# A change to a kernel

A Trainium2 kernel in raw Bass. Each change is traced through the code before it is run; then its result is given, and at the end why.

## The inputs

From the reference program:

~~~python
D_MODEL = 1024
BATCH = 1
SEQ = 2048
DEPTH = 1
GDN_HEADS = 4
GDN_DK = 128
GDN_DV = 128
CONV_K = 4
CHUNK = 64
ATTN_HEADS = 8
ATTN_DH = 64
DILATED_PAIRS = ((128, 1), (512, 4), (2048, 16))
QBLK = 128
NUM_BUCKETS = 32
REL_MAX_DIST = 2048
N_GROUPS = 4
EXPERTS_PER_GROUP = 8
N_EXPERTS = N_GROUPS * EXPERTS_PER_GROUP
TOP_K = 2
D_EXPERT = 256
MOE_BLK = 128
EPS = 1e-6
NEG_INF = -1e30
GDN_QK_W = GDN_HEADS * GDN_DK
GDN_V_W = GDN_HEADS * GDN_DV
ATTN_W = ATTN_HEADS * ATTN_DH
MIX_W = GDN_V_W + ATTN_W
GDN_CONV_W = 2 * GDN_QK_W + GDN_V_W
IN_COLS = GDN_CONV_W + GDN_V_W + 2 * GDN_HEADS + 3 * ATTN_W
kernel_name = "hybrid_gdn_dilated_attn_hmoe_block"
_drawn_inputs = setup_inputs
def setup_inputs(seed: int = 0) -> dict:
    key = jax.random.key(seed)
    ks = jax.random.split(key, 22)
    f32 = jnp.float32
    D = D_MODEL
    def nrm(k, shape, scale):
        return jax.random.normal(k, shape, f32) * scale
    dt = jnp.exp(jax.random.uniform(ks[8], (DEPTH, GDN_HEADS), f32, math.log(1e-3), math.log(1e-1)))
    return {
        "x": nrm(ks[0], (BATCH, SEQ, D), 1.0),
        "c": nrm(ks[1], (BATCH, D), 1.0),
        "w_ada": nrm(ks[2], (DEPTH, D, 6 * D), 0.5 * D ** -0.5),
        "b_ada": nrm(ks[3], (DEPTH, 6 * D), 0.02),
        "norm_mix": 1.0 + nrm(ks[4], (DEPTH, D), 0.02),
        "w_in": nrm(ks[5], (DEPTH, D, IN_COLS), D ** -0.5),
        "w_conv": nrm(ks[6], (DEPTH, CONV_K, GDN_CONV_W), CONV_K ** -0.5),
        "a_log": jnp.log(jax.random.uniform(ks[7], (DEPTH, GDN_HEADS), f32, 1.0, 16.0)),
        "dt_bias": dt + jnp.log(-jnp.expm1(-dt)),
        "gdn_norm": 1.0 + nrm(ks[9], (DEPTH, GDN_DV), 0.02),
        "attn_norm": 1.0 + nrm(ks[10], (DEPTH, ATTN_W), 0.02),
        "w_out": nrm(ks[11], (DEPTH, MIX_W, D), MIX_W ** -0.5),
        "rel_bias": nrm(ks[12], (NUM_BUCKETS, ATTN_HEADS), 0.5),
        "norm_ffn": 1.0 + nrm(ks[13], (DEPTH, D), 0.02),
        "w_router_group": nrm(ks[14], (DEPTH, D, N_GROUPS), D ** -0.5),
        "w_router_expert": nrm(ks[15], (DEPTH, D, N_EXPERTS), D ** -0.5),
        "w_gate": nrm(ks[16], (DEPTH, N_EXPERTS, D, D_EXPERT), D ** -0.5),
        "w_up": nrm(ks[17], (DEPTH, N_EXPERTS, D, D_EXPERT), D ** -0.5),
        "w_down": nrm(ks[18], (DEPTH, N_EXPERTS, D_EXPERT, D), D_EXPERT ** -0.5),
        "norm_final": 1.0 + nrm(ks[19], (D,), 0.02),
    }
def setup_inputs(seed=0):
    import zlib
    import numpy as np
    out = dict(_drawn_inputs(seed))
    spreads = {}
    factors = {'norm_mix': 3.374,
     'gdn_norm': 4.375,
     'attn_norm': 3.958,
     'norm_ffn': 2.683,
     'norm_final': 2.801}
    for name, (base, spread) in spreads.items():
        noise = np.random.default_rng([zlib.crc32(name.encode()), seed]).standard_normal(out[name].shape)
        drawn = base * np.exp(spread * noise) if base else spread * noise
        out[name] = __import__('jax').numpy.asarray(drawn.astype(out[name].dtype))
    for name, factor in factors.items():
        out[name] = (out[name] * factor).astype(out[name].dtype)
    return out
~~~

## The kernel

This version passes the check below. Parts that the changes do not touch are left out, as marked.

~~~python
import concourse.bass as bass
from concourse import mybir
from contextlib import ExitStack, contextmanager
F32 = mybir.dt.float32
I32 = mybir.dt.int32
U32 = mybir.dt.uint32
ALU = mybir.AluOpType
ACT = mybir.ActivationFunctionType
AX = mybir.AxisListType
P = 128
T = 2048
NT = T // P
D = 1024
KD = D // P
EPS = 1e-6
# ... lines 16 to 21 left out
AH = 8
DH = 64
AW = AH * DH
BR = ((1, 16), (4, 4), (16, 1))
NB = len(BR)
# ... lines 27 to 31 left out
UN = 4
# ... lines 33 to 35 left out
SB = 32
# ... lines 37 to 50 left out
WGU = KD * 2 * DE
WD = DE // P * D
def bucket_constants():
# ... lines 54 to 70 left out
    for n, (dil, _) in enumerate(BR):
# ... lines 72 to 80 left out
class Chain:
    def __init__(self, eng, sem):
        self.eng, self.sem, self.base, self.n = eng, sem, 0, 0
    def __call__(self, ins):
        self.n += 1
        ins.then_inc(self.sem, 1)
        self.eng.wait_ge(self.sem, self.base + self.n)
    @contextmanager
    def loop(self, times, per):
        start, self.n = self.base + self.n, 0
        with self.eng.Fori(0, times) as i:
            self.base = i * per + start
            yield i
            assert self.n == per, (self.n, per)
        self.base, self.n = start + times * per, 0
class Signal:
    def __init__(self, sem, step, credit):
        self.inc, self.step, self.credit = (sem, step), step, credit
    def n(self, n):
        return self.inc[0], n * self.step + self.credit * self.step
class Room:
    def __init__(self, nc, tag):
        self.nc, self.tag, self.ctx, self.all, self.sem_list = nc, tag, ExitStack(), [], []
    def __enter__(self):
        return self
    def __exit__(self, *a):
        self.ctx.close()
        if self.sem_list:
            self.nc.clear_and_free_semaphores(self.sem_list)
            self.nc.all_engine_barrier()
    def sb(self, name, shape, dt=F32):
        return self.ctx.enter_context(self.nc.sbuf_tensor(f"{self.tag}_{name}", shape, dt))
    def plain(self, name):
        self.sem_list.append(self.nc.alloc_semaphore(name=f"{self.tag}_{name}"))
        return self.sem_list[-1]
    def sig(self, name, step=1, credit=1):
        s = Signal(self.plain(name), step, credit)
        if credit:
            self.all.append(s)
        return s
    def sigs(self, name, n=2, step=1, credit=1):
        return [self.sig(f"{name}{k}", step, credit) for k in range(n)]
    def block(self):
        for s in self.all:
            self.nc.sync.sem_inc(s.inc[0], s.step * s.credit)
        return self.nc.Block()
def row_bc(ap, n, offset=0):
    return bass.AP(ap.tensor, ap.offset + offset, [[0, P], [1, n]])
# ... lines 129 to 134 left out
def condition_and_project(nc, m, a):
    HALVES = 2
    KH = KD // HALVES
    NW, NX = 3, 3
# ... lines 139 to 144 left out
    with Room(nc, "cp") as R:
# ... lines 146 to 156 left out
        junk = R.sb("junk", [P, D])
        eps = R.sb("eps", [P, 1])
        ss = R.sb("ss", [P, NX])
        ps = m.ps
        S = R.sigs
# ... lines 162 to 164 left out
        w_in, bb_in, x_in = S("w_in", NW, 16), S("bb_in", 2, 16), S("x_in", NX, 16)
        z_out, v_out = S("z_out", 2, 16), S("v_out", 2, 16)
        eps_set, w_used, acc_ready, sum_done, mod_ready, gain_ready = (R.sig(n) for n in ("eps_set", "w_used", "acc_ready", "sum_done", "mod_ready", "gain_ready"))
        std_ready, xg_ready, h_ready, tr_done, ht_ready = (R.sig(n) for n in ("std_ready", "xg_ready", "h_ready", "tr_done", "ht_ready"))
        a_done, b_done, c_done, za_ready, zb_ready, vb_ready, vc_ready, ba_ready = (R.sig(n) for n in ("a_done", "b_done", "c_done", "za_ready", "zb_ready", "vb_ready", "vc_ready", "ba_ready"))
        dve_self, act_self = R.plain("dve_self"), R.plain("act_self")
        gain, shift, gain2 = m.mod[:, D:2 * D], m.mod[:, 0:D], m.mod[:, 4 * D:5 * D]
# ... lines 172 to 177 left out
        with R.block() as block:
            @block.sync
            def _(sp):
# ... lines 181 to 188 left out
                def load_bias(n):
                    if n >= 2:
                        sp.wait_ge(*mod_ready.n(n - 1))
                    sp.dma_start(bb[:, n % 2, :], row_bc(a["b_ada"], BANK, n * BANK)).then_inc(*bb_in[n % 2].inc)
                def load_x(t):
                    if t >= NX:
                        sp.wait_ge(*xg_ready.n(t - NX + 1))
                    sp.dma_start(x[:, t % NX, :], a["x"][t]).then_inc(*x_in[t % NX].inc)
# ... lines 197 to 211 left out
                sp.dma_start(nrm[:, :], row_bc(a["norm_mix"], D)).then_inc(*nrm_in.inc)
# ... lines 213 to 223 left out
                sp.dma_start(nrm[:, :], row_bc(a["norm_ffn"], D)).then_inc(*nrm_in.inc)
# ... lines 225 to 239 left out
            @block.tensor
            def _(pe):
# ... lines 242 to 282 left out
            @block.scalar
            def _(act):
                link = Chain(act, act_self)
                def squares(t):
                    b = t % NX
                    act.wait_ge(*x_in[b].n(t // NX + 1))
                    if t >= NX:
                        act.wait_ge(*xg_ready.n(t - NX + 1))
                    link(nc.scalar.activation(junk[:, :], x[:, b, :], ACT.Square, accum_out=ss[:, b:b + 1]))
                    nc.scalar.activation(ss[:, b:b + 1], ss[:, b:b + 1], ACT.Sqrt, bias=eps[:, :], scale=1.0 / D).then_inc(*std_ready.inc)
# ... lines 293 to 296 left out
                act.wait_ge(*eps_set.n(1))
# ... lines 298 to 313 left out
            @block.vector
            def _(dve):
                link = Chain(dve, dve_self)
                V = nc.vector
                def weigh(n):
# ... lines 319 to 333 left out
                    if half == HALVES - 1 or n < HALVES * FIRST:
                        dve.sem_inc(*acc_ready.inc)
# ... lines 336 to 339 left out
                def make_h(t):
                    b, c = t % 2, t % NX
                    dve.wait_ge(*std_ready.n(t + 1))
                    link(V.reciprocal(ss[:, c:c + 1], ss[:, c:c + 1]))
                    dve.wait_ge(*x_in[c].n(t // NX + 1))
                    if t >= 2:
                        dve.wait_ge(*tr_done.n(t - 1))
                    V.scalar_tensor_tensor(h[:, b, :], x[:, c, :], ss[:, c:c + 1], gain, ALU.mult, ALU.mult).then_inc(*xg_ready.inc)
                    dve.wait_ge(*xg_ready.n(t + 1))
                    V.tensor_tensor(h[:, b, :], h[:, b, :], shift, ALU.add).then_inc(*h_ready.inc)
                V.memset(eps[:, :], EPS).then_inc(*eps_set.inc)
# ... lines 351 to 359 left out
                V.scalar_tensor_tensor(gain, gain, 1.0, nrm[:, :], ALU.add, ALU.mult).then_inc(*gain_ready.inc)
# ... lines 361 to 381 left out
def project_channels(nc, m, a):
# ... lines 383 to 392 left out
    with Room(nc, "pc") as R:
# ... lines 394 to 409 left out
        junk = late[:, SB * SB:2 * SB * SB].rearrange("p (b n) -> p b n", b=2)
# ... lines 411 to 426 left out
        S = R.sigs
# ... lines 428 to 442 left out
        dve_self, act_self, pool_self = R.plain("dve_self"), R.plain("act_self"), R.plain("pool_self")
# ... lines 444 to 467 left out
        with R.block() as block:
            @block.sync
            def _(sp):
# ... lines 471 to 589 left out
            @block.gpsimd
            def _(pool):
# ... lines 592 to 601 left out
                link = Chain(pool, pool_self)
# ... lines 603 to 634 left out
            @block.tensor
            def _(pe):
# ... lines 637 to 740 left out
            @block.scalar
            def _(act):
                link = Chain(act, act_self)
# ... lines 744 to 763 left out
                def decay(c):
# ... lines 765 to 769 left out
                    nc.scalar.activation(d1[:, b, :], d1[:, b, :], ACT.Exp, scale=-1.0).then_inc(*dec_ready.inc)
                    nc.scalar.activation(d2[:, b, :], d2[:, b, :], ACT.Exp).then_inc(*dec_ready.inc)
                def squares(c, n, bank, first, done, ready):
                    act.wait_ge(*done.n(c + 1))
                    act.wait_ge(*ready.n(c))
                    for h in range(GH):
                        ins = nc.scalar.activation(junk[:, n, hs(h)], ps[:, bank, hs(h)], ACT.Square, accum_out=m.ssq[:, c, first + h:first + h + 1])
# ... lines 777 to 783 left out
                act.dma_start(al[:, :], row_bc(a["a_log"], GH)).then_inc(*small_in.inc)
                act.dma_start(dtb[:, :], row_bc(a["dt_bias"], GH)).then_inc(*small_in.inc)
# ... lines 786 to 790 left out
                link(nc.scalar.activation(t[:, 0, :, :], t[:, 0, :, :], ACT.Exp, scale=-1.0))
                nc.scalar.activation(t[:, 1, :, :], t[:, 0, :, :], ACT.Ln, bias=1.0).then_inc(*sp_ready.inc)
# ... lines 793 to 818 left out
            @block.vector
            def _(dve):
                link = Chain(dve, dve_self)
# ... lines 822 to 927 left out
                def decayed_products(c):
# ... lines 929 to 933 left out
                    link(V.tensor_scalar(rk2[:, c, :], m.ssq[:, c, GH:], EPS, None, ALU.add))
# ... lines 935 to 988 left out
def deltanet(nc, m, a):
    with Room(nc, "gd") as R:
# ... lines 991 to 1000 left out
        gain = R.sb("gain", [P, P])
        eps = R.sb("eps", [P, 1])
        ps = m.ps
        Y, ZZ, ZT, KS, U, DS, O = 0, 1, 2, 3, 4, 5, 6
        S = R.sigs
        gain_in, later_in, zeroed, eps_set = R.sig("gain_in", 16), R.sig("later_in", 16), R.sig("zeroed"), R.sig("eps_set")
# ... lines 1007 to 1009 left out
        o_done, o_ready, osq_ready, std_ready, rstd_ready, y_out_ready = (R.sig(n) for n in ("o_done", "o_ready", "osq_ready", "std_ready", "rstd_ready", "y_out_ready"))
        nstd_ready, nrm_ready, vk_ready = R.sig("nstd_ready"), R.sig("nrm_ready"), R.sig("vk_ready")
        nrm = R.sb("nrm", [P, NT, 2 * GH])
        bias = m.bias[:, :].rearrange("p (n h k) -> p n h k", n=NB, h=AH)
        bias_in = R.sig("bias_in", 16)
        pool_self, dve_self = R.plain("pool_self"), R.plain("dve_self")
# ... lines 1016 to 1025 left out
        with R.block() as block:
            @block.sync
            def _(sp):
# ... lines 1029 to 1066 left out
                sp.dma_start(gain[:, :], row_bc(a["gdn_norm"], P)).then_inc(*gain_in.inc)
# ... lines 1068 to 1087 left out
            @block.gpsimd
            def _(pool):
                link = Chain(pool, pool_self)
                nc.gpsimd.memset(dz[1][:, :], 0.0).then_inc(*zeroed.inc)
                nc.gpsimd.memset(dzt[1][:, :], 0.0).then_inc(*zeroed.inc)
                pool.wait_ge(*gain_in.n(1))
                pool.wait_ge(*nrm_ready.n(1))
                def scaled_v(c):
                    b = c % 2
                    pool.wait_ge(*vb_in[b].n(c // 2 + 1))
                    nc.gpsimd.tensor_tensor(h4(vb[:, b, :]), h4(vb[:, b, :]), nrm[:, c, GH:].unsqueeze(2).to_broadcast([P, GH, P]), ALU.mult).then_inc(*vk_ready.inc)
                scaled_v(0)
                for c in range(NT):
                    b = c % 2
                    if c + 1 < NT:
                        scaled_v(c + 1)
                    pool.wait_ge(*o_ready.n(c + 1))
                    link(nc.gpsimd.tensor_tensor(h4(o[:, b, :]), h4(o[:, b, :]), gain[:, :].unsqueeze(1).to_broadcast([P, GH, P]), ALU.mult))
                    pool.wait_ge(*z_in[b].n(c // 2 + 1))
                    link(nc.gpsimd.tensor_tensor(o[:, b, :], o[:, b, :], z[:, b, :], ALU.mult))
                    pool.wait_ge(*rstd_ready.n(c + 1))
                    nc.gpsimd.tensor_tensor(h4(o[:, b, :]), h4(o[:, b, :]), st[:, b, :].unsqueeze(2).to_broadcast([P, GH, P]), ALU.mult).then_inc(*y_out_ready.inc)
            @block.tensor
            def _(pe):
# ... lines 1112 to 1147 left out
                def outputs(c):
# ... lines 1149 to 1155 left out
                    if c >= 2:
                        pe.wait_ge(*o_ready.n(c - 1))
# ... lines 1158 to 1175 left out
            @block.scalar
            def _(act):
                act.wait_ge(*eps_set.n(1))
                nc.scalar.activation(nrm[:, :, :], m.ssq[:, :, :], ACT.Sqrt, bias=eps[:, :]).then_inc(*nstd_ready.inc)
                act.wait_ge(*nrm_ready.n(2))
                for c in range(NT):
                    b = c % 2
                    if c in (4, 7, 10):
                        n = (c - 4) // 3
                        src = bass.AP(m.bias_d.tensor, n * AH * P * BIAS_W + P - 1, [[BIAS_W - 1, P], [P * BIAS_W, AH], [1, 2 * P]])
                        act.dma_start(bias[:, n, :, :], src).then_inc(*bias_in.inc)
                    act.wait_ge(*u_done.n(c + 1))
                    if c >= 2:
                        act.wait_ge(*ds_done.n(c - 1))
                        act.wait_ge(*o_done.n(c - 1))
                    nc.scalar.copy(u[:, b, :], ps[:, U, :]).then_inc(*u_ready.inc)
                    act.wait_ge(*o_done.n(c + 1))
                    if c >= 2:
                        act.wait_ge(*y_out_ready.n(c - 1))
                    act.wait_ge(*out[b].n(c // 2))
                    for h in range(GH):
                        ins = nc.scalar.activation(o2[:, hs(h)], ps[:, O + b, hs(h)], ACT.Square, scale=nrm[:, c, h:h + 1], accum_out=st[:, b, h:h + 1])
                    ins.then_inc(*osq_ready.inc)
                    nc.scalar.copy(o[:, b, :], ps[:, O + b, :]).then_inc(*o_ready.inc)
                    act.wait_ge(*osq_ready.n(c + 1))
                    nc.scalar.activation(st[:, b, :], st[:, b, :], ACT.Sqrt, bias=eps[:, :], scale=1.0 / P).then_inc(*std_ready.inc)
                act.wait_ge(*bias_in.n(NB))
            @block.vector
            def _(dve):
                nc.vector.memset(eps[:, :], EPS).then_inc(*eps_set.inc)
                nc.vector.memset(state[:, 0, :], 0.0).then_inc(*s_ready.inc)
                link = Chain(dve, dve_self)
# ... lines 1208 to 1264 left out
def attention(nc, m, a):
# ... lines 1266 to 1289 left out
    def numbers(unit):
        (u0, _, _, types, _), i, j = unit
# ... lines 1292 to 1294 left out
    def place(unit):
        (_, branch, _, _, first), i, j = unit
        return branch, BR[branch][0], first(i, j)
    with Room(nc, "at") as R:
        qk = m.qk
        bias = m.bias[:, :].rearrange("p (n h k) -> p n h k", n=NB, h=AH)
# ... lines 1301 to 1309 left out
        v_in, out = R.sigs("v_in", 2, 16), R.sigs("out", 2, 16)
        q_ready, k_ready, o_ready = R.sigs("q_ready"), R.sigs("k_ready"), R.sigs("o_ready")
        s_done, s_read, max_ready, p_ready = R.sigs("s_done", credit=3), R.sigs("s_read"), R.sigs("max_ready"), R.sigs("p_ready")
        pt_done, pt_ready, pv_done = R.sigs("pt_done", credit=2), R.sigs("pt_ready"), R.sigs("pv_done", credit=3)
        with R.block() as block:
            @block.sync
            def _(sp):
                for unit, prev in units(sp):
                    if unit:
                        b, n, n2 = numbers(unit)
                        branch, dil, first = place(unit)
                        sp.wait_ge(*pv_done[1].n(n2 - 2))
                        if first_key(unit) == 0:
                            src = bass.AP(m.v_d.tensor, (first - P * dil) * AW, [[dil * AW, P], [P * dil * AW, 2], [1, AW]])
                            sp.dma_start(v[:, b, :, :], src).then_inc(*v_in[b].inc)
                        else:
                            src = bass.AP(m.v_d.tensor, first * AW, [[dil * AW, P], [1, AW]])
                            sp.dma_start(v[:, b, 1, :], src).then_inc(*v_in[b].inc)
                    if not unit:
                        for b in range(2):
                            sp.wait_ge(*out[b].n(UNITS // 2 - 1))
                            sp.dma_start(m.my[:, b, 0:GW], m.y_d[b]).then_inc(*tile_in.inc)
                            sp.dma_start(m.mo[:, b, :, :], m.o_d[:, b, :, :].rearrange("n p w -> p n w")).then_inc(*tile_in.inc)
                    if prev:
                        b, n, n2 = numbers(prev)
                        branch, dil, first = place(prev)
                        OW = AW + 2 * AH
                        sp.wait_ge(*o_ready[b].n(n + 1))
                        dst = bass.AP(m.o_d.tensor, branch * T * OW + first * OW, [[dil * OW, P], [1, OW]])
                        sp.dma_start(dst, o[:, b, :]).then_inc(*out[b].inc)
                for b in range(2):
                    sp.wait_ge(*out[b].n(UNITS // 2))
                sp.wait_ge(*tile_in.n(4))
            @block.gpsimd
            def _(pool):
                for unit, prev in units(pool):
                    if unit:
                        b, n, n2 = numbers(unit)
                        lo = first_key(unit)
                        branch, dil, first = place(unit)
                        pool.wait_ge(*s_done[1].n(n2 - 2))
                        nc.gpsimd.tensor_copy(qb[:, b, :, :], qk[:, 0:STEPS, bass.DynSlice(first, P, step=dil)]).then_inc(*q_ready[b].inc)
                        nc.gpsimd.tensor_copy(kb[:, b, :, lo:], qk[:, STEPS:, bass.DynSlice(first - (P - lo) * dil, 2 * P - lo, step=dil)]).then_inc(*k_ready[b].inc)
            @block.tensor
            def _(pe):
# ... lines 1355 to 1374 left out
                def sums(unit, s):
                    b, n, n2 = numbers(unit)
                    e, c = s % 2, n2 + s // 2
                    if s == 0:
                        pe.wait_ge(*v_in[b].n(n + 1))
                        pe.wait_ge(*o_ready[b].n(n))
# ... lines 1381 to 1400 left out
            @block.vector
            def _(dve):
                for unit, prev in units(dve):
                    if unit:
                        b, n, n2 = numbers(unit)
                        lo = first_key(unit)
                        for s in range(STEPS):
                            e, c = s % 2, n2 + s // 2
                            dve.wait_ge(*s_done[e].n(c + 1))
                            dve.wait_ge(*pt_done[e].n(c - 1))
                            nc.vector.scalar_tensor_tensor(p[:, s, :, lo:], ps[:, 2 * e:2 * e + 2, lo:2 * P], DH ** -0.5, bias[:, unit[0][1], 2 * s:2 * s + 2, lo:], ALU.mult, ALU.add).then_inc(*s_read[e].inc)
                            dve.wait_ge(*s_read[e].n(c + 1))
                            nc.vector.tensor_reduce(low[:, b, 2 * s:2 * s + 2], p[:, s, :, lo:], AX.X, ALU.max, negate=True).then_inc(*max_ready[e].inc)
                    if prev:
                        b, n, n2 = numbers(prev)
                        dve.wait_ge(*pv_done[1].n(n2 + 2))
                        dve.wait_ge(*p_ready[1].n(n2 + 2))
                        dve.wait_ge(*out[b].n(n))
                        nc.vector.tensor_copy(o[:, b, AW:], low[:, b, :])
                        nc.vector.tensor_copy(o[:, b, 0:AW], ps[:, 6 + b, :]).then_inc(*o_ready[b].inc)
            @block.scalar
            def _(act):
# ... lines 1423 to 1430 left out
                act.dma_start(m.gain[:, :], row_bc(a["attn_norm"], AW)).then_inc(*later_in.inc)
                act.dma_start(m.wr[:, :, :], a["w_router"]).then_inc(*later_in.inc)
                act.dma_start(m.w_out[:, :, :], a["w_out"]).then_inc(*later_in.inc)
                for unit, prev in units(act):
                    for s in range(STEPS):
# ... lines 1436 to 1439 left out
                        if unit:
# ... lines 1441 to 1443 left out
                            for h in range(2):
                                at = 2 * s + h
                                ins = nc.scalar.activation(p[:, s, h, lo:], p[:, s, h, lo:], ACT.Exp, bias=low[:, b, at:at + 1], accum_out=low[:, b, at + AH:at + AH + 1])
# ... lines 1447 to 1454 left out
def mix_and_route(nc, m, a):
# ... lines 1456 to 1459 left out
    with Room(nc, "mo") as R:
        w, wr, gain = m.w_out, m.wr, m.gain
        eps = R.sb("eps", [P, 1])
        y, o = m.my, m.mo
        x, h, ht = (m.bias[:, n * 2 * D:(n + 1) * 2 * D].rearrange("p (b n) -> p b n", b=2) for n in range(3))
# ... lines 1465 to 1469 left out
        ss = R.sb("ss", [P, 2, 2])
        yt = R.sb("yt", [P, 2, KD, P])
        junk = R.sb("junk", [P, D])
# ... lines 1473 to 1500 left out
        S = R.sigs
        eps_set = R.sig("eps_set")
        tile_in, x_in = S("tile_in", 2, 16), S("x_in", 2, 16)
        diff_ready, exp_ready, sum_ready, sq_ready, y_ready = S("diff_ready"), S("exp_ready"), S("sum_ready"), S("sq_ready"), S("y_ready")
# ... lines 1505 to 1513 left out
        seen, seen_sp, slot_out, lists_in = R.plain("seen"), R.plain("seen_sp"), R.plain("slot_out"), R.plain("lists_in")
        dve_self, act_self = R.plain("dve_self"), R.plain("act_self")
# ... lines 1516 to 1540 left out
        with R.block() as block:
            @block.sync
            def _(sp):
# ... lines 1544 to 1548 left out
                def load_x(t, b, q):
                    sp.wait_ge(*x2_out[b].n(q))
                    sp.sem_inc(seen_sp, 1)
                    sp.wait_ge(*h_ready[b].n(q))
                    sp.dma_start(x[:, b, :], one(a["x"], t)).then_inc(*x_in[b].inc)
# ... lines 1554 to 1559 left out
                sp.dma_start(m.acc_d[NT], zero[:, :]).then_inc(*zero_out.inc)
# ... lines 1561 to 1568 left out
                for e in range(NWB):
                    sp.dma_start(m.big[:, e * WGU:(e + 1) * WGU].rearrange("p (k n) -> p k n", k=KD), one(a["w_gate_up"], first[e])).then_inc(*first_in.inc)
# ... lines 1571 to 1575 left out
            @block.gpsimd
            def _(pool):
                flat = m.list_d.rearrange("r s x -> (r s) x")
                with pool.Fori(0, PAIRS) as q:
                    pool.wait_ge(*pos_ready.n(q + 1))
                    pool.sem_inc(seen, 1)
                    for n in range(2):
                        for t in range(2):
                            pool.indirect_dma_start(out=flat, out_offset=bass.IndirectOffsetOnAxis(ap=dest[:, n, t:t + 1].bitcast(U32), axis=0),
                                                    in_=slots[:, n, t, :], in_offset=None).then_inc(slot_out, 16)
                    pool.wait_ge(slot_out, q * 64 + 64)
                    pool.sem_inc(*scattered.inc)
                pool.wait_ge(*row_ready.n(1))
                pool.sem_inc(seen, 1)
                for n in range(UN):
                    pool.indirect_dma_start(out=lists[:, n * HB:(n + 1) * HB, :].rearrange("p s x -> p (s x)"), out_offset=None, in_=m.list_d.rearrange("r (n s) x -> (r n) (s x)", n=UN),
                                            in_offset=bass.IndirectOffsetOnAxis(ap=coli[:, n:n + 1].bitcast(U32), axis=0)).then_inc(lists_in, 16)
                pool.wait_ge(lists_in, UN * 16)
                pool.sem_inc(*lists_ready.inc)
                for b in range(2):
                    pool.wait_ge(*h_out[b].n(NT // 2))
                pool.wait_ge(*zero_out.n(2))
                pool.wait_ge(*slots_ready.n(1))
                for b in range(2):
                    pool.indirect_dma_start(out=m.xg[:, b, :], out_offset=None, in_=m.h_d.rearrange("t p n -> (t p) n"),
                                            in_offset=bass.IndirectOffsetOnAxis(ap=m.slot_tok[:, b:b + 1].bitcast(U32), axis=0)).then_inc(m.xg_in[b], 16)
            @block.tensor
            def _(pe):
# ... lines 1604 to 1687 left out
            @block.vector
            def _(dve):
                link = Chain(dve, dve_self)
                V = nc.vector
                V.memset(eps[:, :], EPS).then_inc(*eps_set.inc)
# ... lines 1693 to 1711 left out
                def normed(b, q):
                    dve.wait_ge(*sq_ready[b].n(q + 1))
                    link(V.reciprocal(ss[:, b, 0:1], ss[:, b, 0:1]))
                    V.scalar_tensor_tensor(y[:, b, GW:2 * GW], o[:, b, 0, 0:AW], ss[:, b, 0:1], gain[:, :], ALU.mult, ALU.mult).then_inc(*y_ready[b].inc)
# ... lines 1716 to 1718 left out
                def add_out(b, q):
# ... lines 1720 to 1722 left out
                    dve.wait_ge(*x_in[b].n(q + 1))
                    gated(b, 0, 2).then_inc(*x2_ready[b].inc)
                def router_in(b, q):
                    dve.wait_ge(*x2_ready[b].n(q + 1))
                    dve.wait_ge(*xsq_ready[b].n(q + 1))
                    link(V.reciprocal(ss[:, b, 1:2], ss[:, b, 1:2]))
                    link(V.scalar_tensor_tensor(h[:, b, :], x[:, b, :], ss[:, b, 1:2], gain2, ALU.mult, ALU.mult))
# ... lines 1730 to 1781 left out
                table = m.big[:, 0:NE * NE].rearrange("p (i j) -> p i j", i=NE)
# ... lines 1783 to 1845 left out
                dve.wait_ge(*x_in[1].n(q + 1))
# ... lines 1847 to 1898 left out
            @block.scalar
            def _(act):
                link = Chain(act, act_self)
                act.wait_ge(*eps_set.n(1))
# ... lines 1903 to 1908 left out
                def squares(b, q):
                    act.wait_ge(*sum_ready[b].n(q + 1))
                    link(nc.scalar.activation(junk[:, 0:AW], o[:, b, 0, 0:AW], ACT.Square, accum_out=ss[:, b, 0:1]))
                    nc.scalar.activation(ss[:, b, 0:1], ss[:, b, 0:1], ACT.Sqrt, bias=eps[:, :], scale=1.0 / AW).then_inc(*sq_ready[b].inc)
# ... lines 1913 to 1929 left out
                def x2_squares(b, q):
                    act.wait_ge(*x2_ready[b].n(q + 1))
                    link(nc.scalar.activation(junk[:, :], x[:, b, :], ACT.Square, accum_out=ss[:, b, 1:2]))
                    nc.scalar.activation(ss[:, b, 1:2], ss[:, b, 1:2], ACT.Sqrt, bias=eps[:, :], scale=1.0 / D).then_inc(*xsq_ready[b].inc)
                def store_x2(t, b):
                    act.dma_start(one(m.acc_d, t), x[:, b, :]).then_inc(*x2_out[b].inc)
# ... lines 1936 to 1985 left out
def experts(nc, m, a):
    with Room(nc, "ex") as R:
        idx, to = R.sb("idx", [P, 2], I32), R.sb("to", [P, 2], I32)
        xg = m.xg
        xt = m.bias[:, 0:D].rearrange("p (k n) -> p k n", k=KD)
        sg, hid, hidt = (m.bias[:, D + n * DE:D + (n + 1) * DE] for n in range(3))
        hidt = hidt.rearrange("p (k n) -> p k n", k=DE // P)
        wgu, wd = m.big, m.wd
        wgu2 = R.sb("wgu2", [P, UN - 1, WGU])
        spare = D + 3 * DE
        wd2 = [[m.mod[:, 2 * D:3 * D], m.mod[:, 3 * D:4 * D]], [m.mod[:, 4 * D:5 * D], m.cst[:, C_UI:C_UI + D]],
               [m.bias[:, spare:spare + D], m.bias[:, spare + D:spare + 2 * D]]]
        y = m.mod[:, 0:2 * D].rearrange("p (b n) -> p b n", b=2)
        zero = y[:, 1, :]
        ps = m.ps
        S = R.sigs
        idx_ready, xg_in, seen = S("idx_ready"), m.xg_in, R.plain("seen")
        added, zero_set, seen_sp = R.sig("added"), R.sig("zero_set"), R.plain("seen_sp")
        wgu_in, wd_in = [R.sig(f"wgu_in{b}", 16, 2) for b in range(NWB)], [R.sig(f"wd_in{b}", 16, 2) for b in range(NWB)]
        gu_half = R.sig("gu_half")
        gu_done, y_done = R.sig("gu_done"), R.sig("y_done")
        xt_done, xt_ready, sg_ready, hid_ready = S("xt_done"), S("xt_ready"), S("sg_ready"), S("hid_ready")
        ht_done, ht_ready, y_ready, out = S("ht_done"), S("ht_ready"), S("y_ready"), [R.plain("out0"), R.plain("out1")]
# ... lines 2009 to 2014 stand in the diff
            with eng.Fori(0, NBLK // 2 - 1) as i:
                with eng.If(i < pairs):
                    yield i * 2 + 1, 1, i, False, False
                    yield i * 2 + 2, 0, i + 1, False, False
            yield pairs * 2 + 1, 1, pairs, False, True
        def started(eng, t):
            return eng.value_load(m.by_block[0:1, 0, bass.ds(t, 1)], min_val=1, max_val=NE)
        def at(eng, t, u):
            return eng.value_load(m.by_block[0:1, 1 + u, bass.ds(t, 1)], min_val=0, max_val=NWB - 1)
        def loads_of(b, experts):
            return ((experts + (NWB - 1 - b)) >> 2) - 1
        with R.block() as block:
            @block.sync
            def _(sp):
                def expert(e):
                    return sp.value_load(m.order[0:1, bass.ds(e, 1)], min_val=0, max_val=NE - 1)
                def free(e):
                    return sp.value_load(m.by_expert[0:1, bass.ds(e, 1)], min_val=0, max_val=NBLK)
                def load_gate_up(e, b, blocks_done):
                    sp.wait_ge(*gu_done.n(blocks_done))
                    sp.sem_inc(seen_sp, 1)
                    sp.dma_start(wgu[:, b * WGU:(b + 1) * WGU].rearrange("p (k n) -> p k n", k=KD), one(a["w_gate_up"], expert(e))).then_inc(*wgu_in[b].inc)
                def load_down(e, b, blocks_done):
                    sp.wait_ge(*y_done.n(blocks_done))
                    sp.sem_inc(seen_sp, 1)
                    sp.dma_start(wd[:, b * WD:(b + 1) * WD].rearrange("p (k n) -> p k n", k=DE // P), one(a["w_down"], expert(e))).then_inc(*wd_in[b].inc)
                def load_next(e, b):
                    last = free(e - 1)
                    load_gate_up(e, b, free(e))
                    load_down(e - 1, (b - 1) % NWB, last)
                load_gate_up(NWB, 0, free(NWB))
                with sp.Fori(0, NE // NWB - 2) as i:
                    for b in range(NWB):
                        load_next(NWB * i + (NWB + 1 + b), (b + 1) % NWB)
# ... lines 2049 to 2054 stand in the diff
                sums = m.acc_d.rearrange("t p n -> (t p) n")
                def gather(b, q):
                    pool.wait_ge(*xt_done[b].n(q))
                    pool.sem_inc(seen, 1)
                    pool.wait_ge(*idx_ready[b].n(q))
                    pool.sem_inc(seen, 1)
                    pool.indirect_dma_start(out=xg[:, b, :], out_offset=None, in_=rows,
                                            in_offset=bass.IndirectOffsetOnAxis(ap=idx[:, b:b + 1].bitcast(U32), axis=0)).then_inc(xg_in[b], 16)
                def add_y(b, q):
                    pool.wait_ge(out[1 - b], q * 16 + 16)
                    pool.sem_inc(*added.inc)
                    pool.wait_ge(*y_ready[b].n(q + 1))
                    pool.sem_inc(seen, 1)
                    pool.indirect_dma_start(out=sums, out_offset=bass.IndirectOffsetOnAxis(ap=to[:, b:b + 1].bitcast(U32), axis=0),
                                            in_=y[:, b, :], in_offset=None, compute_op=ALU.add).then_inc(out[b], 16)
                pool.wait_ge(*zero_set.n(1))
                pool.indirect_dma_start(out=sums, out_offset=bass.IndirectOffsetOnAxis(ap=m.slot_tok[:, NBLK:NBLK + 1].bitcast(U32), axis=0),
                                        in_=zero[:, :], in_offset=None, compute_op=ALU.add).then_inc(out[1], 16)
                for t, b, q, head, tail in blocks(pool):
                    if not tail:
                        gather(b, q + 1)
                    if not head:
# ... lines 2077 to 2082 stand in the diff
            def _(pe):
                def turn_x(b, q):
                    pe.wait_ge(xg_in[b], q * 16 + 16)
                    b1, q1 = before(b, q)
                    pe.wait_ge(*xt_ready[b1].n(q1 + 1))
                    for k in range(KD):
                        last = nc.tensor.transpose(ps[:, k // 4, (k % 4) * P:(k % 4 + 1) * P], xg[:, b, k * P:(k + 1) * P], m.ident)
                    last.then_inc(*xt_done[b].inc)
                def gate_up(t, b, q, slot):
                    pe.wait_ge(*xt_ready[b].n(q + 1))
                    pe.wait_ge(*hid_ready[b].n(q))
                    for k in range(KD):
                        if k % (KD // 2) == 0:
                            pe.wait_ge(*gu_by_act.n(t * 2 + (1 + k // (KD // 2))))
                            pe.wait_ge(*gu_by_dve.n(t * 2 + (1 + k // (KD // 2))))
                        nc.tensor.matmul(ps[0:HB, 2 + b, :], xt[:, k, 0:HB], wgu[:, bass.ds(slot * WGU + k * 2 * DE, 2 * DE)], start=(k == 0), stop=(k == KD - 1))
                        for u in range(1, UN):
                            last = nc.tensor.matmul(ps[u * HB:(u + 1) * HB, 2 + b, :], xt[:, k, u * HB:(u + 1) * HB], wgu2[:, u - 1, k * 2 * DE:(k + 1) * 2 * DE], start=(k == 0), stop=(k == KD - 1))
# ... lines 2101 to 2117 left out
                for t, b, q, head, tail in blocks(pe):
# ... lines 2119 to 2125 left out
                    pe.wait_ge(*hid_ready[b].n(q + 1))
# ... lines 2127 to 2134 left out
            @block.scalar
            def _(act):
# ... lines 2137 to 2142 left out
                def copy_gate_up(t, h, weights):
# ... lines 2144 to 2150 left out
                    nc.scalar.copy(wgu2[:, 0, h * half:(h + 1) * half], wgu[:, bass.ds(weights[1] * WGU + h * half, half)]).then_inc(*gu_by_act.inc)
# ... lines 2152 to 2163 left out
                for t, b, q, head, tail in blocks(act):
                    if b:
                        weights = weights_of(t)
                    if not tail:
                        next_weights = weights_of(t + 1)
                        copy_gate_up(t + 1, 0, next_weights)
                    act.wait_ge(*gu_done.n(t + 1))
                    b1, q1 = before(b, q)
                    act.wait_ge(*hid_ready[b1].n(q1 + 1))
                    nc.scalar.activation(sg[:, :], ps[:, 2 + b, 0:DE], ACT.Silu).then_inc(*sg_ready[b].inc)
                    if not tail:
                        take_x(t + 1, *after(b, q))
                        copy_gate_up(t + 1, 1, next_weights)
                    act.wait_ge(*ht_done[b].n(q + 1))
                    act.wait_ge(*y_done.n(t))
                    nc.scalar.copy(hidt[:, :, :].rearrange("p k n -> p (k n)"), ps[:, 4, 0:DE]).then_inc(*ht_ready[b].inc)
# ... lines 2180 to 2188 stand in the diff
                    nc.vector.tensor_copy(to[:, b:b + 1], m.slot_tok[:, bass.ds(t, 1)])
                    nc.vector.scalar_tensor_tensor(y[:, b, :], ps[:, 6:8, :].rearrange("p n w -> p (n w)"), m.slot_gate[:, bass.ds(t, 1)], gate, ALU.mult, ALU.mult).then_inc(*y_ready[b].inc)
                def take_idx(t, b):
                    nc.vector.tensor_copy(idx[:, b:b + 1], m.slot_tok[:, bass.ds(t, 1)]).then_inc(*idx_ready[b].inc)
                def weights_of(t):
                    return started(dve, t), at(dve, t, 2), at(dve, t, 3)
                def copy_gate_up(t, h, weights):
                    half = WGU // 2
                    if h:
                        dve.wait_ge(*gu_done.n(t))
                    else:
                        for b in range(NWB):
                            dve.wait_ge(*wgu_in[b].n(loads_of(b, weights[0])))
                        dve.wait_ge(*gu_half.n(t))
                    for u in (2, 3):
                        ins = nc.vector.tensor_copy(wgu2[:, u - 1, h * half:(h + 1) * half], wgu[:, bass.ds(weights[u - 1] * WGU + h * half, half)])
                    ins.then_inc(*gu_by_dve.inc)
                def copy_down(t, weights):
# ... lines 2207 to 2209 left out
                    nc.vector.tensor_copy(m.bias[:, spare:spare + WD], wd[:, bass.ds(weights[2] * WD, WD)]).then_inc(*d_by_dve.inc)
# ... lines 2211 to 2213 left out
                for t, b, q, head, tail in blocks(dve):
                    if b:
                        weights = weights_of(t)
                    if not tail:
                        next_weights = weights_of(t + 1)
                        copy_gate_up(t + 1, 0, next_weights)
                    dve.wait_ge(*gu_done.n(t + 1))
                    dve.wait_ge(*sg_ready[b].n(q + 1))
                    b1, q1 = before(b, q)
                    dve.wait_ge(*ht_done[b1].n(q1 + 1))
                    nc.vector.tensor_tensor(hid[:, :], sg[:, :], ps[:, 2 + b, DE:], ALU.mult).then_inc(*hid_ready[b].inc)
                    if not tail:
                        copy_gate_up(t + 1, 1, next_weights)
                        dve.wait_ge(xg_in[b], q * 16 + 16)
                        take_idx(t + 2, b)
                    if not head:
                        take_y(t - 1, *before(b, q))
# ... lines 2231 to 2293 stand in the diff
    m.out = out
    with ExitStack() as ctx:
        def sb(name, shape, dt=F32):
            return ctx.enter_context(nc.sbuf_tensor(name, shape, dt))
        def dram(name, shape, dt=F32):
            return nc.dram_tensor(name, shape, dt, kind="Internal").ap()
        m.cst = sb("cst", [P, C_END])
        m.mod = sb("mod", [P, 6 * D])
        m.ba = sb("ba", [P, NT * 8])
        m.g = sb("g", [P, NT, GH])
        m.gsum = sb("gsum", [P, NT * GH])
        m.beta, m.nbe = sb("beta", [P, NT * GH]), sb("nbe", [P, NT * GH])
        m.ssq = sb("ssq", [P, NT, 2 * GH])
        m.kdec, m.sdec = sb("kdec", [P, NT * GH]), sb("sdec", [P, NT * GH])
        m.order = m.kdec[:, 0:NE].bitcast(I32)
# ... lines 2309 to 2321 left out
        m.h_d, m.acc_d = dram("h_d", [NT + 1, P, D]), dram("acc_d", [NT + 1, P, D])
# ... lines 2323 to 2327 left out
        m.big = big = sb("big", [P, NT * D])
        m.ht = big[:, :].rearrange("p (k n) -> p k n", k=KD)
        m.qk = big[:, :].rearrange("p (c n) -> p c n", n=T)
        m.first = [m.mod[:, k * GW:(k + 1) * GW] for k in range(4)]
        with nc.sbuf_tensor("w_chan", [P, KD, P], F32) as m.w_chan:
            for phase in PHASES[:2]:
                phase(nc, m, a)
        m.bias = sb("bias", [P, NB * AH * 2 * P])
        deltanet(nc, m, a)
        m.w_out = ctx.enter_context(nc.sbuf_tensor("w_out", [P, KD, D], F32))
        m.wd = m.w_out[:, :, :].rearrange("p k n -> p (k n)")
        m.xg = m.bias[:, 4 * D:6 * D].rearrange("p (b n) -> p b n", b=2)
        with ExitStack() as held:
            m.my = m.mod[:, 0:2 * D].rearrange("p (b n) -> p b n", b=2)
            m.gain = held.enter_context(nc.sbuf_tensor("gain", [P, AW], F32))
            m.wr = held.enter_context(nc.sbuf_tensor("wr", [P, KD, NG + NE], F32))
            m.mo = held.enter_context(nc.sbuf_tensor("mo", [P, 2, NB, AW + 2 * AH], F32))
            for phase in PHASES[3:5]:
                phase(nc, m, a)
        for phase in PHASES[5:]:
            phase(nc, m, a)
def kernel(**inputs):
# ... lines 2350 to 2363 left out
    arrays = {
# ... lines 2365 to 2368 left out
        "norm_mix": x["norm_mix"], "norm_ffn": x["norm_ffn"], "norm_final": x["norm_final"],
# ... lines 2370 to 2387 left out
~~~

## The check

Each version is built for the chip and then run in the instruction-level simulator with its race detector on. The run must end, and the outputs must be finite and agree with the reference within bounds. A version can fail by a data race, a semaphore race, a deadlock, NaN or inf, wrong values, a read of memory that it has not written, or a refusal by the build. The simulator fills memory that was never written with NaN and refuses most reads of bytes that still belong to an earlier tile.

## Change 1, to the kernel above

~~~diff
--- before.py
+++ after.py
@@ -2009,6 +2009,14 @@
         R.sem_list.extend(m.xg_in)
         gu_by_act, gu_by_dve, d_by_act, d_by_dve = (R.sig(n, 1, 0) for n in ("gu_by_act", "gu_by_dve", "d_by_act", "d_by_dve"))
         gate = m.mod[:, 5 * D:6 * D]
+        last_x = m.big[:, :].rearrange("p (t n) -> p t n", n=D)
+        last_gain, junk = wgu2[:, 0, 0:D], wgu2[:, 1, 0:D]
+        ss, eps = R.sb("ss", [P, NT]), R.sb("eps", [P, 1])
+        eps_set, weights_free, all_added = (R.sig(n, 1, 0) for n in ("eps_set", "weights_free", "all_added"))
+        gain_in, last_out = R.sig("gain_in", 16, 0), R.sig("last_out", 16, 0)
+        last_in = R.sigs("last_in", NT, 16, 0)
+        sq_ready, o_ready = (R.sig(n, 1, 0) for n in ("sq_ready", "o_ready"))
+        dve_self, act_self = R.plain("dve_self"), R.plain("act_self")
         def blocks(eng):
             pairs = eng.value_load(m.pairs[0:1, 0:1], min_val=1, max_val=NBLK // 2 - 1)
             yield 0, 0, 0, True, False
@@ -2049,6 +2057,15 @@
                 for e in range(NE - NWB + 1, NE):
                     load_next(e, e % NWB)
                 load_down(NE - 1, NWB - 1, free(NE - 1))
+                sp.wait_ge(*weights_free.n(1))
+                sp.dma_start(last_gain, row_bc(a["norm_final"], D)).then_inc(*gain_in.inc)
+                sp.wait_ge(*all_added.n(1))
+                for t in range(NT):
+                    sp.dma_start(last_x[:, t, :], m.acc_d[t]).then_inc(*last_in[t].inc)
+                for t in range(NT):
+                    sp.wait_ge(*o_ready.n(t + 1))
+                    sp.dma_start(m.out[t], last_x[:, t, :]).then_inc(*last_out.inc)
+                sp.wait_ge(*last_out.n(NT))
             @block.gpsimd
             def _(pool):
                 rows = m.h_d.rearrange("t p n -> (t p) n")
@@ -2077,6 +2094,7 @@
                         add_y(*before(b, q))
                 add_y(1, q)
                 pool.wait_ge(out[1], q * 16 + 32)
+                pool.sem_inc(*all_added.inc)
                 pool.wait_ge(xg_in[0], q * 16 + 32)
                 pool.sem_inc(seen, 1)
             @block.tensor
@@ -2180,9 +2198,17 @@
                     copy_down(t, weights)
                     if not tail:
                         weights = next_weights
+                link = Chain(act, act_self)
+                act.wait_ge(*eps_set.n(1))
+                act.wait_ge(*weights_free.n(1))
+                for t in range(NT):
+                    act.wait_ge(*last_in[t].n(1))
+                    link(nc.scalar.activation(junk, last_x[:, t, :], ACT.Square, accum_out=ss[:, t:t + 1]))
+                    nc.scalar.activation(ss[:, t:t + 1], ss[:, t:t + 1], ACT.Sqrt, bias=eps[:, :], scale=1.0 / D).then_inc(*sq_ready.inc)
             @block.vector
             def _(dve):
                 nc.vector.memset(zero[:, :], 0.0).then_inc(*zero_set.inc)
+                nc.vector.memset(eps[:, :], EPS).then_inc(*eps_set.inc)
                 def take_y(t, b, q):
                     dve.wait_ge(*y_done.n(t + 1))
                     dve.wait_ge(*added.n(t))
@@ -2231,63 +2257,19 @@
                     copy_down(t, weights)
                     if not tail:
                         weights = next_weights
+                dve.wait_ge(*hid_ready[1].n(q + 1))
+                dve.sem_inc(*weights_free.inc)
                 take_y(t, 1, q)
-def finish(nc, m, a):
-    NBUF = 4
-    with Room(nc, "fi") as R:
-        x = R.sb("x", [P, NBUF, D])
-        gain = R.sb("gain", [P, D])
-        o = R.sb("o", [P, NBUF, D])
-        junk = R.sb("junk", [P, D])
-        ss = R.sb("ss", [P, NT])
-        eps = R.sb("eps", [P, 1])
-        gain_in, eps_set = R.sig("gain_in", 16), R.sig("eps_set")
-        x_in, out = R.sigs("x_in", NBUF, 16), R.sigs("out", NBUF, 16)
-        sq_ready, o_ready = R.sig("sq_ready"), R.sig("o_ready")
-        dve_self, act_self = R.plain("dve_self"), R.plain("act_self")
-        with R.block() as block:
-            @block.sync
-            def _(sp):
-                def load(t):
-                    if t >= NBUF:
-                        sp.wait_ge(*o_ready.n(t - NBUF + 1))
-                    sp.dma_start(x[:, t % NBUF, :], m.acc_d[t]).then_inc(*x_in[t % NBUF].inc)
-                load(0)
-                load(1)
-                sp.dma_start(gain[:, :], row_bc(a["norm_final"], D)).then_inc(*gain_in.inc)
-                for t in range(2, NBUF):
-                    load(t)
-                for t in range(NT):
-                    sp.wait_ge(*o_ready.n(t + 1))
-                    sp.dma_start(m.out[t], o[:, t % NBUF, :]).then_inc(*out[t % NBUF].inc)
-                    if t + NBUF < NT:
-                        load(t + NBUF)
-                for b in range(NBUF):
-                    sp.wait_ge(*out[b].n(NT // NBUF))
-            @block.scalar
-            def _(act):
-                link = Chain(act, act_self)
-                act.wait_ge(*eps_set.n(1))
-                for t in range(NT):
-                    b = t % NBUF
-                    act.wait_ge(*x_in[b].n(t // NBUF + 1))
-                    link(nc.scalar.activation(junk[:, :], x[:, b, :], ACT.Square, accum_out=ss[:, t:t + 1]))
-                    nc.scalar.activation(ss[:, t:t + 1], ss[:, t:t + 1], ACT.Sqrt, bias=eps[:, :], scale=1.0 / D).then_inc(*sq_ready.inc)
-            @block.vector
-            def _(dve):
                 link = Chain(dve, dve_self)
-                nc.vector.memset(eps[:, :], EPS).then_inc(*eps_set.inc)
                 dve.wait_ge(*gain_in.n(1))
                 for t in range(NT):
-                    b = t % NBUF
                     dve.wait_ge(*sq_ready.n(t + 1))
                     link(nc.vector.reciprocal(ss[:, t:t + 1], ss[:, t:t + 1]))
-                    dve.wait_ge(*x_in[b].n(t // NBUF + 1))
-                    dve.wait_ge(*out[b].n(t // NBUF))
-                    nc.vector.scalar_tensor_tensor(o[:, b, :], x[:, b, :], ss[:, t:t + 1], gain[:, :], ALU.mult, ALU.mult).then_inc(*o_ready.inc)
+                    dve.wait_ge(*last_in[t].n(1))
+                    nc.vector.scalar_tensor_tensor(last_x[:, t, :], last_x[:, t, :], ss[:, t:t + 1], last_gain, ALU.mult, ALU.mult).then_inc(*o_ready.inc)
 class Shared:
     pass
-PHASES = (condition_and_project, project_channels, deltanet, attention, mix_and_route, experts, finish)
+PHASES = (condition_and_project, project_channels, deltanet, attention, mix_and_route, experts)
 def block_kernel(nc, a, out):
     m = Shared()
     m.NCH = NCONV + 2 * AW // P
~~~

### Trace

**Step 1. Inventory.**
- Hunk 1, names: `last_x` views `m.big` as [P,16,1024]. `last_gain` and `junk` are the first 1024 columns of `wgu2` planes 0 and 1. `ss` and `eps` are new tiles. New semaphores, all credit 0 or plain: `eps_set`, `weights_free`, `all_added`, `gain_in`, `last_out`, `last_in[0..15]`, `sq_ready`, `o_ready`, `dve_self`, `act_self`.
- Hunk 2, SP: gain load, 16 loads into `last_x`, 16 stores to `m.out`, a final wait.
- Hunk 3, Pool: `all_added` increment.
- Hunk 4, ACT: squares and roots after the block loop. DVE: memset of `eps`.
- Hunk 5, DVE: `weights_free`, then the final scaling. Phase `finish` is removed, along with the room boundary before it; `PHASES` loses an entry.

**Step 2. Shapes and names.** WGU = 8·2·256 = 4096. `load_next` indexes slots modulo NWB, and `loads_of` shifts by 2, so NWB = 4 and the slots span 16384 columns. `m.big` is NT·D = 16384 columns, so `last_x` covers exactly the four weight slots. `wgu2` is [P,3,4096], so both 1024-column slices fit. `R.sigs("last_in", NT, 16, 0)` matches `sigs(name, n, step, credit)`. A credit of 0 skips `self.all`, so `n(1)` is 1 or 16, the real count. The new tiles hold 64 and 4 bytes per partition; the width of `cst` is left out, so no total can be formed, and the growth is tiny. About 25 semaphores join about 40 in the room, and the skill's overview gives 256 per core.

**Step 3. Can `last_x` loads overwrite weights still being read?** SP passes `sp.wait_ge(*weights_free.n(1))` first. DVE raises it after `dve.wait_ge(*hid_ready[1].n(q + 1))`. After the generator, t = 2·pairs+1, b = 1, q = pairs. Blocks with b = 1 have q = 0..pairs, giving pairs+1 increments plus one credit; the wait asks pairs+2. With pairs = 1: blocks t = 0(b0), 1(b1), 2(b0), 3(b1), two increments, wait 3 = 2+1. It is met by the last block's product and not before.
That product was issued after `dve.wait_ge(*gu_done.n(t + 1))`, the last gate-up on PE, which reads `wgu[slot]` and `wgu2`. The increment of `gu_done` is in left-out lines, but its count gates the PSUM read of all the block's sums, so it belongs to the finished group.

**Step 4. Other readers of the slots.** ACT's and DVE's copies for the last block end in `gu_by_act` and `gu_by_dve`, at 2 per block. PE waits `t * 2 + 1` and `t * 2 + 2` on both before its halves, so both engines' reads of `wgu` and writes of `wgu2` precede `gu_done`. In the tail block, `if not tail` suppresses any further gate-up copy. `copy_down` stays after the product, but its printed line reads `wd`, which is `m.w_out`, and writes `m.bias`.

**Step 5. Can a weight DMA still be in flight when `last_x` is loaded?** The DMA page says one queue orders no two DMAs, so a waited completion is needed. SP issues expert 4, then 6 trips of 4 (experts 5..28), then 29, 30, 31: 28 loads, seven per slot. Each `wgu_in[b]` ends at 32+112 = 144. DVE waits `loads_of(b, weights[0])`; at 32 started experts that is (35−b)>>2, less 1, or 7 for b = 0..3, hence 144. So if `started` is NE at the last block, all seven per slot have landed before `weights_free`.
`started` is filled by left-out lines. Its maximum is NE, and a count of experts begun by the final block should be 32 when each has tokens; 4096 assignments over 32 experts average 128 each. This stays the one unseen support.

**Step 6. `last_gain` and `junk` in `wgu2`.** Plane 0 was written by ACT and plane 1 by DVE, both read by PE. All are ordered before `weights_free` by step 4. The gain DMA is behind that semaphore, and so is ACT's Square through `act.wait_ge(*weights_free.n(1))`. DVE reads the gain after `gain_in.n(1)` = 16, one DMA. The slices are disjoint, and nothing else writes them.

**Step 7. Are all accumulations into `acc_d` complete?** The old room barrier has gone. `add_y(1, q)` waits `out[0]` ≥ 16·pairs+16; `out[0]` gets pairs+1 DMAs, so that is its full total. Then `pool.wait_ge(out[1], q * 16 + 32)`: the initial zero add plus pairs+1 adds gives 16·pairs+32, again the full total. For pairs = 1 that is 32 and 48. `all_added` follows, and SP waits it before any read of `m.acc_d[t]`. Full counts mean landed data, by the DMA page. Rows of `acc_d` stored by `mix_and_route` are before this room.

**Step 8. ACT's trips.** t = 0: `last_in[0]` ≥ 16, Square into `junk`, accumulator into `ss[:,0]`, chain wait 1, Sqrt, `sq_ready` 1. t = 7: chain 8. t = 15: chain 16, `sq_ready` 16. Each Square's write of `junk` is completed by the chain wait before the next. `eps` is written by the memset with `eps_set` before ACT uses it, and ACT waits it. Square and Sqrt have SBUF operands, which ScalarE may use.

**Step 9. DVE's in-place scaling.** For t: `sq_ready` ≥ t+1 follows Sqrt, which follows the completed Square, so ACT's read of `last_x[:, t]` is over before DVE writes it. Reciprocal is chained, so the [P,1] scalar is not stale, the hazard the VectorE page warns of. `last_in[t]` is waited too. Input and output coincide exactly, and a two-tensor form has no 2-port mode. Both inputs begin at partition 0. `take_y(t, 1, q)` stands before the new `for t`, so it sees the block's t.

**Step 10. Stores.** SP waits `o_ready` 1..16, increments by one engine in order, then sends `last_x[:, t]` out. No load reuses a slice. `last_out` is shared by 16 DMAs but waited only at 256, the full total, so partial increments cannot satisfy it early. Each `last_in` has one DMA. The clears on exit follow these waits.

**Step 11. Could it hang?** SP reaches `weights_free` after its last `load_down`, which needs only `y_done` at an earlier block. DVE raises `weights_free` before `take_y` and needs nothing from the new SP part. Pool's last add needs `y_ready` from `take_y`; then come `all_added`, loads, ACT, DVE, stores. There is no cycle. ACT's wait on `weights_free` comes after its own tail `copy_down`, so DVE and PE are not starved. `PHASES[5:]` now holds `experts` alone, and `[3:5]` is unchanged.

**Step 12. Weighing.** No fault was found in the printed lines. The riskiest new access is the DMA into `last_x` over weight slots; `dve.wait_ge(*hid_ready[1].n(q + 1))` before `weights_free` closes it, with the final `wgu_in` counts resting on the unseen `started` table. The forecast is that the version should pass; a data race over a late weight load is the remaining possibility.

Verdict before the run: it passes the check (chance of passing: 88 in 100).

### Result

The version passed the check. It also gave the right result on a Trainium2 chip.

## Why change 1 passed

A near version failed with a semaphore race:

~~~text
SemaphoreRace: Activation (I-14782) waits for semaphore $143 ex_last_in >= 16, which can be met by SP (I-13169) (incremented it to 16) and also by SP (I-13177) (incremented it to 144): on hardware the wait may pass after either.
~~~

From that version to this one:

~~~diff
--- before.py
+++ after.py
@@ -2014,5 +2014,6 @@
         ss, eps = R.sb("ss", [P, NT]), R.sb("eps", [P, 1])
         eps_set, weights_free, all_added = (R.sig(n, 1, 0) for n in ("eps_set", "weights_free", "all_added"))
-        gain_in, last_in, last_out = (R.sig(n, 16, 0) for n in ("gain_in", "last_in", "last_out"))
+        gain_in, last_out = R.sig("gain_in", 16, 0), R.sig("last_out", 16, 0)
+        last_in = R.sigs("last_in", NT, 16, 0)
         sq_ready, o_ready = (R.sig(n, 1, 0) for n in ("sq_ready", "o_ready"))
         dve_self, act_self = R.plain("dve_self"), R.plain("act_self")
@@ -2061,5 +2062,5 @@
                 sp.wait_ge(*all_added.n(1))
                 for t in range(NT):
-                    sp.dma_start(last_x[:, t, :], m.acc_d[t]).then_inc(*last_in.inc)
+                    sp.dma_start(last_x[:, t, :], m.acc_d[t]).then_inc(*last_in[t].inc)
                 for t in range(NT):
                     sp.wait_ge(*o_ready.n(t + 1))
@@ -2202,5 +2203,5 @@
                 act.wait_ge(*weights_free.n(1))
                 for t in range(NT):
-                    act.wait_ge(*last_in.n(t + 1))
+                    act.wait_ge(*last_in[t].n(1))
                     link(nc.scalar.activation(junk, last_x[:, t, :], ACT.Square, accum_out=ss[:, t:t + 1]))
                     nc.scalar.activation(ss[:, t:t + 1], ss[:, t:t + 1], ACT.Sqrt, bias=eps[:, :], scale=1.0 / D).then_inc(*sq_ready.inc)
@@ -2265,5 +2266,5 @@
                     dve.wait_ge(*sq_ready.n(t + 1))
                     link(nc.vector.reciprocal(ss[:, t:t + 1], ss[:, t:t + 1]))
-                    dve.wait_ge(*last_in.n(t + 1))
+                    dve.wait_ge(*last_in[t].n(1))
                     nc.vector.scalar_tensor_tensor(last_x[:, t, :], last_x[:, t, :], ss[:, t:t + 1], last_gain, ALU.mult, ALU.mult).then_inc(*o_ready.inc)
 class Shared:
~~~

The easiest place to break was the burst of sixteen loads: SP issues every `sp.dma_start(last_x[:, t, :], m.acc_d[t])` with no wait between them, while ACT and DVE take the tiles one by one. `last_in = R.sigs("last_in", NT, 16, 0)` gives each load its own semaphore. `act.wait_ge(*last_in[t].n(1))` then means 16 increments, and only load t can supply them.

In the near version all loads raised one `last_in`, with `n(t + 1)` waited. The message shows ACT's wait for 16 open to two SP increments: I-13169, which brought it to 16, and I-13177, which brought it to 144. Since 144 = 9·16, the second is likely the load of t = 8. The message gives the failure: different increments can meet one wait, and the later one is ordered neither after the wait nor after the increments that the wait counted. The Trainium skill's DMA page gives the hardware reason: engines finish independently, so a later DMA's early completions can fill the count before the first has landed.

`last_out` may stay shared because its only wait is for 16·16 = 256, the whole total. The loads into `m.big` also come after the waits on `weights_free` and `all_added`; the first follows the last block's product, the second the full counts of both `out` semaphores.

The trace in hindsight. The forecast was right. Step 10 decided it with "Each `last_in` has one DMA", and explained why the shared `last_out` is safe at 256; it did not spell out what a shared `last_in` would have done, which the near version's run shows. Recounted: 28 weight loads, seven per slot, 32+112 = 144; 25 new semaphores; `hid_ready[1]` at pairs+2. Step 5 rested on the left-out `started` table, step 3 on the left-out `gu_done` increment, and step 11 partly on the left-out `free` values. The pass settles these for the inputs run; other routings are not run.

To carry over. When a change issues several DMAs without waits between them and consumers wait for each in turn, check that each in-flight DMA has its own semaphore; one shared semaphore is sound only where each increment that a wait does not count is ordered after that wait or after the increments that it counted, as when the sole wait is for the full total.
